# A change to a kernel

A Trainium2 kernel in Tile for eight cores. Each change is traced through the code before it is run; then its result is given, and at the end why.

## The inputs

From the reference program:

~~~python
D_MODEL = 1024
BATCH = 1
SEQ = 512
DEPTH = 1
N_META = 16
CHUNK = 64
N_PAD = CHUNK - N_META
GLA_HEADS = 4
GLA_DK = 128
GLA_DV = 256
GLA_KEY = GLA_HEADS * GLA_DK
GLA_VAL = GLA_HEADS * GLA_DV
GATE_RANK = 16
GATE_TAU = 16.0
SSM_WIDTH = D_MODEL
SSM_GROUP = 16
SSM_GROUPS = SSM_WIDTH // SSM_GROUP
SSM_STATE = 64
D_FF = 4 * D_MODEL
EPS = 1e-6
Q_END = GLA_KEY
K_END = Q_END + GLA_KEY
V_END = K_END + GLA_VAL
R_END = V_END + GLA_VAL
A_END = R_END + GATE_RANK
U_END = A_END + SSM_WIDTH
G1_END = U_END + D_MODEL
IN_WIDTH = G1_END + D_MODEL
kernel_name = "hybrid_gla_s5_gated_block"
~~~

The reference program's inputs, by name, type and shape, before any split over the cores:

~~~text
x: bfloat16 [1, 512, 1024]
meta_tokens: bfloat16 [16, 1024]
g_mix_pre: bfloat16 [1, 1024]
w_in: bfloat16 [1, 1024, 6160]
w_gate_up: bfloat16 [1, 16, 512]
b_gate: bfloat16 [1, 512]
gla_norm_g: bfloat16 [1, 4, 256]
w_o_gla: bfloat16 [1, 1024, 1024]
a_re: bfloat16 [1, 64, 64]
a_im: bfloat16 [1, 64, 64]
log_step: bfloat16 [1, 64]
b_re: bfloat16 [1, 64, 64, 16]
b_im: bfloat16 [1, 64, 64, 16]
c_re: bfloat16 [1, 64, 16, 64]
c_im: bfloat16 [1, 64, 16, 64]
d_skip: bfloat16 [1, 1024]
w_glu: bfloat16 [1, 1024, 2048]
b_glu: bfloat16 [1, 2048]
w_out: bfloat16 [1, 1024, 1024]
g_mix_post: bfloat16 [1, 1024]
g_ffn_pre: bfloat16 [1, 1024]
w_ff1: bfloat16 [1, 1024, 4096]
w_ff2: bfloat16 [1, 4096, 1024]
g_ffn_post: bfloat16 [1, 1024]
~~~

## The kernel

This version passes the check below.

~~~python
import math
import concourse.bass as bass
from concourse import mybir
from concourse.libnrt import PhysicalAddress, get_dma_mask_from_physical, logical_to_physical_core_id
P = 128
GROUPS = [list(range(8))]
ALL = ("core_a", "core_b", "hbm")
PAIR = ("core_a", "core_b")
def input_shard_spec():
    return {
        "x": (None, ALL, None),
        "w_gate_up": (None, None, PAIR),
        "b_gate": (None, PAIR),
        "gla_norm_g": (None, PAIR, "hbm"),
        "a_re": (None, ALL, None),
        "a_im": (None, ALL, None),
        "log_step": (None, ALL),
        "b_re": (None, ALL, None, None),
        "b_im": (None, ALL, None, None),
        "c_re": (None, ALL, None, None),
        "c_im": (None, ALL, None, None),
        "d_skip": (None, ALL),
        "w_ff1": (None, None, ALL),
        "w_ff2": (None, ALL, None),
    }
def kernel(tc, ins, outs):
    nc = tc.nc
    bf = mybir.dt.bfloat16
    f32 = mybir.dt.float32
    u16 = mybir.dt.uint16
    A = mybir.AluOpType
    AF = mybir.ActivationFunctionType
    X = mybir.AxisListType.X
    out = outs[0]
    V, S, G, T, SP = nc.vector, nc.scalar, nc.gpsimd, nc.tensor, nc.sync
    EPS = 1e-6
    TWO_PI = 2.0 * math.pi * (1.0 - 2.0e-7)
    MAGIC = 12582912.0
    def pos(s):
        return 2 * s if s < 4 else 15 - 2 * s
    with tc.sbuf_pool(name="sb", bufs=1) as pool, tc.psum_pool(name="ps", bufs=8) as pp:
        cnt = [0]
        def sb(shape, dt, name, tag=None):
            return pool.tile(shape, dt, name=name, tag=tag or name)
        def ps(shape=(P, 512), dt=f32, name=None):
            cnt[0] += 1
            return pp.tile(list(shape), dt, name=name or f"ps{cnt[0]}", tag="bank")
        ms_ctx = tc.manual_schedule(engines={mybir.EngineType.Activation, mybir.EngineType.DVE, mybir.EngineType.PE, mybir.EngineType.Pool, mybir.EngineType.SP})
        ms_ctx.__enter__()
        S.preload_act_table_set("natural_log_exp_and_others")
        def after(inst, dep, why):
            tc.add_manual_dep(inst.ins, dep.ins.name,
                              mybir.DependencyInfo(mybir.DependencyClass.Sync, mybir.DependencyReason.DATA), reason=why)
        xT = sb([P, 4, 8, 2, 64], bf, "xT")
        xTf = [xT[:, q].rearrange("p r k t -> p r (k t)") for q in range(4)]
        ga = sb([P, 8, 512], bf, "ga")
        orr = sb([P, 8, 2, 64], bf, "orr")
        orf = orr[:].rearrange("p r a t -> p r (a t)")
        zr_ = sb([P, 8, 64], bf, "zr_")
        yr = sb([P, 8, 64], bf, "yr")
        c_a = tc.collective(replica_groups=GROUPS, shared_outs=xTf + [ga[:], orf, zr_[:], yr[:]], sems=8)
        ca = c_a.__enter__()
        xo = sb([80, 1024], bf, "xo")
        SP.dma_start(out=xo[0:64], in_=ins["x"][0])
        S.dma_start(out=xo[64:80], in_=ins["meta_tokens"][:, :])
        prm = sb([32, P], bf, "prm")
        SP.dma_start(out=prm[24:32], in_=ins["g_mix_pre"][0].rearrange("(k p) -> k p", p=P))
        pid = SP.partition_id()
        head = pid // 2
        odd = pid % 2
        prm2 = sb([19, P], bf, "prm2")
        S.dma_start(out=prm[8:16].rearrange("g (f n) -> g f n", f=2), in_=ins["a_im"][0].unsqueeze(1).broadcast_to([8, 2, 64]))
        S.dma_start(out=prm[0:8].rearrange("g (f n) -> g f n", f=2), in_=ins["a_re"][0].unsqueeze(1).broadcast_to([8, 2, 64]))
        S.dma_start(out=prm[16:24].rearrange("g (s h) -> g s h", s=8), in_=ins["d_skip"][0].rearrange("(g h) -> g h", h=16).unsqueeze(1).broadcast_to([8, 8, 16]))
        ident = sb([P, P], bf, "ident")
        V.memset(ident[:], 0.0)
        G.affine_select(out=ident[:], in_=ident[:], pattern=[[-1, P]], compare_op=A.not_equal, fill=1.0, base=0, channel_multiplier=1)
        ls = sb([P, 8], bf, "ls")
        G.dma_start(out=ls[:], in_=ins["log_step"][0:1, :].broadcast_to([P, 8]))
        bb2 = sb([P, 2, 8, 16], bf, "bb2")
        bst, bsw = bb2[:, 0], bb2[:, 1]
        idx = sb([P, 84], f32, "idx")
        G.iota(idx[:, 0:9], pattern=[[1, 9]], base=0, channel_multiplier=0, allow_small_or_imprecise_dtypes=True)
        G.iota(idx[:, 9:17:2], pattern=[[-1, 4]], base=7, channel_multiplier=0, allow_small_or_imprecise_dtypes=True)
        G.iota(idx[:, 10:17:2], pattern=[[1, 4]], base=0, channel_multiplier=0, allow_small_or_imprecise_dtypes=True)
        G.iota(idx[:, 17:84], pattern=[[1, 67]], base=0, channel_multiplier=0, allow_small_or_imprecise_dtypes=True)
        bgr = sb([1, 128], bf, "bgr")
        G.dma_start(out=bgr[:], in_=ins["b_gate"][0:1, :])
        G.dma_start(out=prm2[16:17], in_=ins["gla_norm_g"][0])
        idp = sb([P, 8, 16], bf, "idp")
        for s_ in range(8):
            G.tensor_copy(idp[:, s_, :], ident[:, 16 * pos(s_):16 * pos(s_) + 16])
        def wload(name, start, n):
            t = sb([P, 8, n], bf, name)
            return t, SP.dma_start(out=t[:], in_=ins["w_in"][0, :, bass.ds(start, n)].rearrange("(k p) n -> p k n", p=P))
        wu, _ = wload("wu", pid * 128 + 3088, 128)
        wa = sb([P, 8, 2, 16], bf, "wa")
        SP.dma_start(out=wa[:, :, 0, :], in_=ins["w_in"][0, :, 3072:3088].rearrange("(k p) n -> p k n", p=P))
        cld = sb([P, 2, 2, 64], bf, "cld")
        SP.dma_start(out=cld[:, 0, 0, :], in_=ins["c_re"][0].rearrange("g h n -> (g h) n"))
        SP.dma_start(out=cld[:, 0, 1, :], in_=ins["c_im"][0].rearrange("g h n -> (g h) n"))
        wgu = sb([P, 128], bf, "wgu")
        SP.dma_start(out=wgu[:], in_=ins["w_gate_up"][0].unsqueeze(0).broadcast_to([8, 16, 128]))
        epst = sb([P, 1], f32, "epst")
        V.memset(epst[:], EPS)
        onesf = sb([P, 1], f32, "onesf")
        V.memset(onesf[:], 1.0)
        hpi = sb([P, 1], f32, "hpi")
        V.memset(hpi[:], TWO_PI / 4)
        ln2 = sb([P, 1], f32, "ln2")
        V.memset(ln2[:], math.log(2.0))
        ones = sb([P, P], bf, "ones")
        V.memset(ones[:], 1.0)
        sg = sb([P, 1], f32, "sg")
        V.memset(sg[0:64], -1.0)
        V.memset(sg[64:128], 1.0)
        nsg = sb([P, 2], f32, "nsg")
        for hf in range(2):
            for i, c in enumerate((1.0, TWO_PI)):
                V.memset(nsg[64 * hf:64 * hf + 64, i:i + 1], c * (1 - 2 * hf))
        rst = sb([P, 528], bf, "rst")
        V.memset(rst[:], 1.0)
        V.memset(rst[:, 0:1], 0.0)
        V.memset(rst[:, 16:528].rearrange("p (c t) -> p c t", t=64)[:, :, 0:1], 0.0)
        maskf = sb([P, 64], f32, "maskf")
        V.memset(maskf[:], 1.0)
        ipad = sb([P, 8, 240], bf, "ipad")
        bbpad = sb([P, 8, 48], bf, "bbpad")
        epad = sb([P, 8, 144], bf, "epad")
        sel = sb([P, 4, 64], bf, "sel")
        sT = sb([P, 4, P], bf, "sT")
        V.memset(sT[:], 0.0)
        V.memset(ipad[:], 0.0)
        mask = sb([P, 4, 64], u16, "mask")
        sq = sb([80, 1024], bf, "sq")
        ssx = sb([80, 2], f32, "ssx")
        S.activation(sq[:, 0:512], xo[:, 0:512], AF.Square, accum_out=ssx[:, 0:1])
        V.scalar_tensor_tensor(out=sq[:, 512:1024], in0=xo[:, 512:1024], scalar=1.0 / 1024, in1=xo[:, 512:1024], op0=A.mult, op1=A.mult, accum_out=ssx[:, 1:2])
        V.tensor_scalar(ssx[:, 1:2], ssx[:, 1:2], EPS, None, op0=A.add)
        V.memset(bbpad[:], 0.0)
        S.activation(ssx[:, 0:1], ssx[:, 0:1], AF.Ln, scale=1.0 / 1024, bias=ssx[:, 1:2])
        S.activation(ssx[:, 0:1], ssx[:, 0:1], AF.Exp, scale=-0.5)
        xn = sb([80, 1024], bf, "xn", "sq")
        ppm = ps((P, 32), bf)
        T.transpose(ppm[:], prm[:], ident[0:32, 0:32])
        prt = sb([P, 32], f32, "prt")
        ar, ai, dd, gpre = prt[:, 0:8], prt[:, 8:16], prt[:, 16:24], prt[:, 24:32]
        V.tensor_copy(prt[:], ppm[:])
        pxr = ps((P, 8, 64), bf)
        for k in range(8):
            T.transpose(pxr[:, k, :], xo[0:64, k * P:(k + 1) * P], ident[0:64, 0:64])
        xrT = sb([P, 8, 64], bf, "xrT")
        pw = ps()
        pt = [ps((P, 2, 80), bf) for q in range(4)]
        xs_ = sb([P, 8, 64], bf, "xs_")
        xTm = sb([P, 8, 16], bf, "xTm")
        for hf in range(2):
            V.tensor_scalar(xn[:, 512 * hf:512 * hf + 512], xo[:, 512 * hf:512 * hf + 512], ssx[:, 0:1], None, op0=A.mult)
            for q in (2 * hf, 2 * hf + 1):
                for j in range(2):
                    k = 2 * q + j
                    T.transpose(pt[q][:, j, :], xn[:, k * P:(k + 1) * P], ident[0:80, 0:80])
        def proj(w, n0=0, n=P):
            a_ = ps((n, 512))
            for k in range(8):
                T.matmul(a_[:], lhsT=w[:, k, n0:n0 + n], rhs=xT[:, k // 2, :, k % 2, :], start=(k == 0), stop=(k == 7))
            return a_
        def projm(w, n=P):
            a_ = ps((n, 16))
            for k in range(8):
                T.matmul(a_[:], lhsT=w[:, k, 0:n], rhs=xTm[:, k, :], start=(k == 0), stop=(k == 7))
            return a_
        def gather(dst, src, i):
            ca.remote_dma_broadcast_einops(dst, src, remote_sem=ca.sems[i], repeat="R p f -> S p R f")
            ca.wait_inc(ca.sems[i], 16, acquire=[dst])
        def a2a(dst, src, i):
            ca.remote_dma_broadcast_einops(dst, src, remote_sem=ca.sems[i], rearrange="R p S f -> S p R f")
            ca.wait_inc(ca.sems[i], 16, acquire=[dst])
        for q in range(4):
            evx = V.tensor_tensor(out=xs_[:, 2 * q:2 * q + 2], in0=pt[q][:, :, 0:64], in1=gpre[:, 2 * q:2 * q + 2].unsqueeze(2).broadcast_to([P, 2, 64]), op=A.mult)
            ca.remote_dma_broadcast_einops(xTf[q], xs_[:, 2 * q:2 * q + 2].rearrange("p k t -> p (k t)"), remote_sem=ca.sems[(0, 5, 6, 7)[q]], repeat="R p f -> S p R f")
        for q in range(4):
            ca.wait_inc(ca.sems[(0, 5, 6, 7)[q]], 16, acquire=[xTf[q]])
        V.tensor_copy(wa[:, :, 1, :], wa[:, :, 0, :])
        V.tensor_copy(ipad[:, :, 112:128], ident[:].rearrange("p (g h) -> p g h", h=16))
        wk, ldk = wload("wk", head * 128 + 512, 128)
        after(ldk, evx, "send the rows first")
        for hf, (n1, n2) in enumerate((("b_re", "b_im"), ("b_im", "b_re"))):
            r = slice(hf * 64, hf * 64 + 64)
            SP.dma_start(out=bb2[r, 0], in_=ins[n1][0].rearrange("g n h -> n g h"))
            SP.dma_start(out=bb2[r, 1], in_=ins[n2][0].rearrange("g n h -> n g h"))
        wv, _ = wload("wv", pid * 128 + 1024, 128)
        wr, _ = wload("wr", pid * 128 + 2048, 128)
        SP.dma_start(out=prm2[0:8], in_=ins["g_mix_post"][0].rearrange("(k p) -> k p", p=P))
        SP.dma_start(out=prm2[8:16], in_=ins["g_ffn_pre"][0].rearrange("(k p) -> k p", p=P))
        for i in range(2):
            SP.dma_start(out=prm2[17 + i:18 + i], in_=ins["b_glu"][0:1, bass.ds(pid * 128 + i * 1024, 128)])
        wq, _ = wload("wq", head * 128, 128)
        wzs, _ = wload("wzs", pid * 128 + 5136, 128)
        wzg, _ = wload("wzg", pid * 128 + 4112, 128)
        wglu = []
        for i in (1, 0):
            t = sb([P, 8, 128], bf, f"wglu{i}")
            SP.dma_start(out=t[:], in_=ins["w_glu"][0, :, bass.ds(pid * 128 + i * 1024, 128)].rearrange("(k p) n -> p k n", p=P))
            wglu.append(t)
        wo = sb([P, 8, 1024], bf, "wo")
        wout = sb([P, 8, 1024], bf, "wout")
        wf1 = sb([P, 8, 512], bf, "wf1")
        wf2 = [sb([P, 2, 1024], bf, f"wf2{i}") for i in range(2)]
        big = []
        for k in range(0, 8, 2):
            big.append((wo[:, k:k + 2, :], ins["w_o_gla"][0, k * P:(k + 2) * P, :].rearrange("(k p) n -> p k n", p=P)))
        for k in range(0, 8, 2):
            big.append((wout[:, k:k + 2, :], ins["w_out"][0, k * P:(k + 2) * P, :].rearrange("(k p) n -> p k n", p=P)))
        for k in range(0, 8, 4):
            big.append((wf1[:, k:k + 4, :], ins["w_ff1"][0, k * P:(k + 4) * P, :].rearrange("(k p) n -> p k n", p=P)))
        for k in range(0, 4, 2):
            big.append((wf2[k // 2][:], ins["w_ff2"][0, k * P:(k + 2) * P, :].rearrange("(k p) n -> p k n", p=P)))
        prev = []
        def run_loads(n, dep=None):
            for i in range(n):
                o_, i_ = big.pop(0)
                d = SP.dma_start(out=o_, in_=i_)
                if i == 0 and dep is not None:
                    after(d, dep, "exchange first")
                prev.append(d)
                if len(prev) > 2:
                    after(d, prev[-3], "pace weight loads")
        run_loads(4)
        ddg = sb([P, 8, P], bf, "ddg")
        G.tensor_tensor(out=ddg[:], in0=idp[:].rearrange("p t h -> p (t h)").unsqueeze(1).broadcast_to([P, 8, P]), in1=dd.unsqueeze(2).broadcast_to([P, 8, P]), op=A.mult)
        dt_ = sb([P, 8], f32, "dt_")
        S.activation(dt_[:], ls[:], AF.Exp)
        S.copy(xrT[:], pxr[:])
        x1 = sb([P, 8], f32, "adt")
        V.tensor_tensor(out=x1[:], in0=ar, in1=dt_[:], op=A.mult)
        th = sb([P, 8], f32, "th")
        V.scalar_tensor_tensor(out=th[:], in0=ai, scalar=1.0 / (2 * math.pi), in1=dt_[:], op0=A.mult, op1=A.mult)
        magx = sb([P, 8, 17], f32, "magx")
        V.tensor_tensor(out=magx[:], in0=idx[:, 0:17].unsqueeze(1).broadcast_to([P, 8, 17]),
                        in1=x1[:].unsqueeze(2).broadcast_to([P, 8, 17]), op=A.mult)
        S.activation(magx[:], magx[:], AF.Exp)
        S.preload_act_table_set("silu_and_others")
        def frac(dst, src, tmp):
            V.tensor_scalar(tmp, src, MAGIC, -MAGIC, op0=A.add, op1=A.add)
            V.tensor_tensor(out=dst, in0=src, in1=tmp, op=A.subtract)
        t8a = sb([P, 8], f32, "t8a")
        frac(th[:], th[:], t8a[:])
        ang = sb([P, 8, 17], f32, "ang")
        angt = sb([P, 8, 17], f32, "angt")
        th8 = sb([P, 8], f32, "th8")
        V.tensor_scalar(th8[:], th[:], 8.0, None, op0=A.mult)
        V.tensor_tensor(out=ang[:], in0=idx[:, 0:17].unsqueeze(1).broadcast_to([P, 8, 17]),
                        in1=th[:].unsqueeze(2).broadcast_to([P, 8, 17]), op=A.mult)
        V.tensor_scalar(t8a[:], th8[:], MAGIC, -MAGIC, op0=A.add, op1=A.add)
        V.tensor_scalar(angt[:], ang[:], MAGIC, -MAGIC, op0=A.add, op1=A.add)
        V.tensor_tensor(out=th8[:], in0=th8[:], in1=t8a[:], op=A.subtract)
        V.tensor_tensor(out=ang[:], in0=ang[:], in1=angt[:], op=A.subtract)
        V.scalar_tensor_tensor(out=angt[:], in0=ang[:], scalar=-1.0, in1=ang[:], op0=A.mult, op1=A.max)
        sin1 = sb([P, 8, 17], f32, "sin1")
        cos1 = sb([P, 8, 17], f32, "cos1")
        S.activation(sin1[:], ang[:], AF.Sin, scale=TWO_PI)
        S.activation(cos1[:], angt[:], AF.Sin, scale=-TWO_PI, bias=hpi[:])
        ang2 = sb([P, 8, 67], f32, "ang2")
        ang2t = sb([P, 8, 67], f32, "ang2t")
        G.tensor_tensor(out=ang2[:], in0=idx[:, 17:84].unsqueeze(1).broadcast_to([P, 8, 67]),
                        in1=th8[:].unsqueeze(2).broadcast_to([P, 8, 67]), op=A.mult)
        for q in range(4):
            V.tensor_tensor(out=xTm[:, 2 * q:2 * q + 2], in0=pt[q][:, :, 64:80], in1=gpre[:, 2 * q:2 * q + 2].unsqueeze(2).broadcast_to([P, 2, 16]), op=A.mult)
        V.tensor_scalar(ang2t[:], ang2[:], MAGIC, -MAGIC, op0=A.add, op1=A.add)
        V.tensor_tensor(out=ang2[:], in0=ang2[:], in1=ang2t[:], op=A.subtract)
        V.scalar_tensor_tensor(out=ang2t[:], in0=ang2[:], scalar=-1.0, in1=ang2[:], op0=A.mult, op1=A.max)
        G.tensor_copy(cld[:, 1, 0, :], cld[:, 0, 1, :])
        G.tensor_copy(cld[:, 1, 1, :], cld[:, 0, 0, :])
        G.tensor_scalar(wgu[:], wgu[:], -0.5, None, op0=A.mult)
        G.tensor_scalar(bgr[:], bgr[:], -1.0, None, op0=A.mult)
        d0 = sb([P, 8, 66], f32, "d0")
        G.tensor_copy(d0[:], magx[:, :, 8:9].broadcast_to([P, 8, 66]))
        G.memset(d0[:, :, 0:1], 0.0)
        ppm2 = ps((P, 19), bf)
        pc = ps((P, 2, P), bf)
        for i in range(3):
            T.matmul(pw[:], lhsT=ones[:], rhs=rst[:, 0:512], start=True, stop=True)
        pal, pu = ps(), ps()
        pmm = ps((P, 3, 16))
        def alow(dst, k, r):
            a = 32 * (k % 4)
            T.matmul(dst[a:a + 32], lhsT=wa[:, k].rearrange("p a b -> p (a b)"), rhs=r, start=(k < 4), stop=(k >= 4), skip_group_check=True)
        def meta(i, w):
            for k in range(8):
                T.matmul(pmm[:, i], lhsT=w[:, k, :], rhs=xTm[:, k, :], start=(k == 0), stop=(k == 7))
        for k in range(8):
            T.matmul(pu[:], lhsT=wu[:, k, :], rhs=xT[:, k // 2, :, k % 2, :], start=(k == 0), stop=(k == 7))
        meta(1, wu)
        for k in range(8):
            alow(pmm[:, 0], k, xTm[:, k, :])
        for k in range(8):
            alow(pal, k, xT[:, k // 2, :, k % 2, :])
        T.transpose(pc[:, 0, :], cld[:, 0].rearrange("p a b -> p (a b)"), ident[:])
        T.transpose(pc[:, 1, :], cld[:, 1].rearrange("p a b -> p (a b)"), ident[:])
        uall = sb([P, 528], bf, "uall")
        al = sb([P, 528], bf, "al")
        S.copy(uall[:, 16:528], pu[:])
        S.copy(uall[:, 0:16], pmm[:, 1])
        S.copy(al[:, 0:16], pmm[:, 0])
        S.copy(al[:, 16:528], pal[:])
        cst = sb([P, 2, 8, 16], bf, "cst")
        S.copy(cst[:].rearrange("p a g h -> p (a g h)"), pc[:].rearrange("p a b -> p (a b)"))
        sint = sb([P, 8, 67], f32, "sint")
        cost = sb([P, 8, 67], f32, "cost")
        S.activation(sint[:], ang2[:], AF.Sin, scale=nsg[:, 1:2])
        S.activation(cost[:], ang2t[:], AF.Sin, scale=-TWO_PI, bias=hpi[:])
        pr = sb([P, 8, 17], f32, "pr")
        pi = sb([P, 8, 17], f32, "pi")
        sq2 = sb([P, 2, 8], f32, "sq2")
        ari = prt[:, 0:16].rearrange("p (a g) -> p a g", a=2)
        V.tensor_tensor(out=sq2[:], in0=ari, in1=ari, op=A.mult)
        den = sb([P, 8], f32, "den")
        V.tensor_tensor(out=pr[:], in0=magx[:], in1=cos1[:], op=A.mult)
        V.tensor_tensor(out=den[:], in0=sq2[:, 0], in1=sq2[:, 1], op=A.add)
        V.tensor_tensor(out=pi[:], in0=magx[:], in1=sin1[:], op=A.mult)
        V.reciprocal(den[:], den[:])
        prb_ = sb([P, 8, 17], bf, "prb_")
        pis = sb([P, 8, 17], bf, "pis")
        V.tensor_copy(prb_[:], pr[:])
        mq = sb([P, 2, 2, 8], f32, "mq")
        V.tensor_tensor(out=mq[:, 0], in0=ari, in1=den[:].unsqueeze(1).broadcast_to([P, 2, 8]), op=A.mult)
        V.tensor_scalar(pis[:], pi[:], sg[:], None, op0=A.mult)
        V.tensor_scalar(mq[:, 1, 0], mq[:, 0, 1], sg[:], -1.0, op0=A.mult, op1=A.mult)
        V.tensor_scalar(mq[:, 1, 1], mq[:, 0, 0], sg[:], None, op0=A.mult)
        prx = sb([P, 8, 8, 16], bf, "prx")
        pix = sb([P, 8, 8, 16], bf, "pix")
        G.tensor_copy(pix[:], pis[:, :, 9:17].unsqueeze(3).broadcast_to([P, 8, 8, 16]))
        u2 = sb([P, 8, 66], bf, "u2")
        pu2 = [ps((P, 2, 66)) for i in range(4)]
        for g2 in range(2):
            for s_ in range(8):
                o_ = 112 - 16 * pos(s_)
                for i in range(4):
                    r_ = slice(32 * i, 32 * i + 32)
                    T.matmul(pu2[i][:, g2, :], lhsT=ipad[r_, 2 * i + g2, o_:o_ + P], rhs=uall[r_, s_::8], start=(s_ == 0), stop=(s_ == 7))
        pg, pgm = ps(), ps((P, 16))
        T.matmul(pgm[:], lhsT=bgr[:], rhs=ones[0:1, 0:16], start=True, stop=False)
        T.matmul(pgm[:], lhsT=wgu[:], rhs=al[:, 0:16], start=False, stop=True)
        T.matmul(pg[:], lhsT=bgr[:], rhs=ones[0:1, :].unsqueeze(1).broadcast_to([1, 4, P]), start=True, stop=False)
        T.matmul(pg[:], lhsT=wgu[:], rhs=al[:, 16:528], start=False, stop=True)
        pk = ps()
        for k in range(8):
            T.matmul(pk[:], lhsT=wk[:, k, :], rhs=xT[:, k // 2, :, k % 2, :], start=(k == 0), stop=(k == 7))
        meta(2, wk)
        pvt = proj(wv)
        zz = sb([P, 2, 8], f32, "zz")
        V.tensor_scalar(zz[:, 0], pr[:, :, 1], -1.0, None, op0=A.add)
        V.tensor_copy(zz[:, 1], pi[:, :, 1])
        pib = sb([P, 8, 9], bf, "pib")
        prs = sb([P, 8, 9], bf, "prs")
        for i in range(4):
            S.copy(u2[:, 2 * i:2 * i + 2, :], pu2[i][:])
        lg = sb([P, 528], f32, "lg")
        S.activation(lg[:, 0:16], pgm[:], AF.Abs)
        S.activation(lg[:, 16:528], pg[:], AF.Abs)
        S.copy(prx[:], prb_[:, :, 9:17].unsqueeze(3).broadcast_to([P, 8, 8, 16]))
        S.preload_act_table_set("natural_log_exp_and_others")
        G.tensor_copy(pib[:], pi[:, :, 0:9])
        V.tensor_scalar(prs[:], pr[:, :, 0:9], sg[:], -1.0, op0=A.mult, op1=A.mult)
        V.tensor_tensor(out=mq[:], in0=mq[:], in1=zz[:].unsqueeze(1).broadcast_to([P, 2, 2, 8]), op=A.mult)
        fri = sb([P, 2, 8], f32, "fri")
        V.tensor_tensor(out=fri[:], in0=mq[:, :, 0], in1=mq[:, :, 1], op=A.add)
        def b4a(t, n):
            return t.unsqueeze(3).broadcast_to([P, 8, n, 16])
        def b4b(t, n):
            return t.unsqueeze(2).broadcast_to([P, 8, n, 16])
        w1 = sb([P, 8, 9, 16], bf, "w1")
        w2 = sb([P, 8, 9, 16], bf, "w2")
        ew = epad[:].rearrange("p g (t h) -> p g t h", h=16)
        G.tensor_tensor(out=w1[:], in0=b4a(prs[:], 9), in1=b4b(cst[:, 0], 9), op=A.mult)
        c2 = sb([P, 8, 8, 16], bf, "c2")
        w3 = sb([P, 8, 8, 16], bf, "w3")
        w4 = sb([P, 8, 8, 16], bf, "w4")
        mn = sb([P, 528], f32, "mn")
        S.activation(lg[:], lg[:], AF.Exp, scale=-1.0)
        S.activation(lg[:], lg[:], AF.Ln, bias=onesf[:])
        bbst = sb([P, 8, 16], bf, "bbst")
        bbsw = sb([P, 8, 16], bf, "bbsw")
        t16 = sb([P, 2, 2, 8, 16], f32, "t16")
        V.tensor_tensor(out=t16[:, 0], in0=bb2[:], in1=fri[:, 0].unsqueeze(1).unsqueeze(3).broadcast_to([P, 2, 8, 16]), op=A.mult)
        V.tensor_tensor(out=t16[:, 1], in0=bb2[:], in1=fri[:, 1].unsqueeze(1).unsqueeze(3).broadcast_to([P, 2, 8, 16]), op=A.mult)
        V.tensor_tensor(out=bbst[:], in0=t16[:, 0, 0], in1=t16[:, 1, 1], op=A.add)
        V.tensor_tensor(out=bbsw[:], in0=t16[:, 0, 1], in1=t16[:, 1, 0], op=A.subtract)
        bl = sb([P, 8, 8, 16], bf, "bl")
        w5 = sb([P, 8, 8, 16], bf, "w5")
        w6 = sb([P, 8, 8, 16], bf, "w6")
        V.tensor_tensor(out=w2[:], in0=b4a(pib[:], 9), in1=b4b(cst[:, 1], 9), op=A.mult)
        G.tensor_tensor(out=ew, in0=w1[:], in1=w2[:], op=A.subtract)
        G.tensor_tensor(out=w3[:], in0=b4a(pis[:, :, 1:9], 8), in1=b4b(cst[:, 0], 8), op=A.mult)
        km = sb([P, 16], bf, "km")
        S.copy(km[:], pmm[:, 2])
        prt2 = sb([P, 19], f32, "prt2")
        V.tensor_tensor(out=w5[:], in0=prx[:], in1=b4b(bbst[:], 8), op=A.mult)
        V.tensor_tensor(out=w6[:], in0=pix[:], in1=b4b(bbsw[:], 8), op=A.mult)
        V.tensor_tensor(out=bl[:], in0=w5[:], in1=w6[:], op=A.add)
        V.tensor_copy(bbpad[:, :, 16:32], bbst[:])
        vT = sb([P, 512], bf, "vT", "sq")
        S.copy(vT[:], pvt[:])
        prr = ps()
        def rmm(k):
            T.matmul(prr[:], lhsT=wr[:, k, :], rhs=xT[:, k // 2, :, k % 2, :], start=(k == 0), stop=(k == 7))
        for k in range(5):
            rmm(k)
        T.transpose(ppm2[:], prm2[:], ident[0:19, 0:19])
        pb = ps((P, 8, P), bf)
        for g in range(8):
            T.transpose(pb[:, g, :], bl[:, g].rearrange("p s h -> p (s h)"), ident[:])
        bm = sb([P, 8, P], bf, "bm")
        S.copy(prt2[:], ppm2[:])
        S.copy(bm[:], pb[:])
        for k in range(5, 8):
            rmm(k)
        V.scalar_tensor_tensor(out=mn[:, 0:16], in0=pgm[:], scalar=0.0, in1=lg[:, 0:16], op0=A.max, op1=A.add)
        V.scalar_tensor_tensor(out=mn[:, 16:528], in0=pg[:], scalar=0.0, in1=lg[:, 16:528], op0=A.max, op1=A.add)
        bc = sb([P, 528], f32, "bc")
        V.tensor_tensor_scan(out=bc[:], data0=rst[:], data1=mn[:], initial=0.0, op0=A.mult, op1=A.add)
        bcm = bc[:, 16:528].rearrange("p (c t) -> p c t", t=64)
        df = sb([P, 528], f32, "df")
        V.tensor_tensor(out=df[:, 0:16], in0=bc[:, 0:16], in1=bc[:, 15:16].broadcast_to([P, 16]), op=A.subtract)
        V.tensor_tensor(out=df[:, 16:528].rearrange("p (c t) -> p c t", t=64), in0=bcm, in1=bcm[:, :, 32:33].broadcast_to([P, 8, 64]), op=A.subtract)
        gpost, gfpre, gn = prt2[:, 0:8], prt2[:, 8:16], prt2[:, 16:17]
        bga, bgb = prt2[:, 17:18], prt2[:, 18:19]
        cs = sb([P, 9], f32, "cs")
        cst_ = sb([P, 8], f32, "cst_")
        G.tensor_tensor(out=cst_[:], in0=bcm[:, :, 63], in1=bcm[:, :, 32], op=A.subtract)
        G.tensor_tensor(out=cs[:, 0:7], in0=cst_[:, 0:7], in1=bcm[:, 1:8, 32], op=A.add)
        G.tensor_copy(cs[:, 7:8], bcm[:, 0, 32:33])
        G.tensor_tensor(out=w4[:], in0=b4a(prb_[:, :, 1:9], 8), in1=b4b(cst[:, 1], 8), op=A.mult)
        for g4 in (slice(0, 4), slice(4, 8)):
            G.tensor_tensor(out=c2[:, g4], in0=w3[:, g4], in1=w4[:, g4], op=A.subtract)
        cosb = sb([P, 8, 64], bf, "cosb")
        sinb = sb([P, 8, 64], bf, "sinb")
        pvpm = ps((16, P))
        for k in range(8):
            T.matmul(pvpm[:], lhsT=xTm[:, k, :], rhs=wv[:, k, :], start=(k == 0), stop=(k == 7))
        pvp = ps((P, 4, P), bf)
        for m in range(4):
            T.transpose(pvp[:, m, :], vT[:, m * P:(m + 1) * P], ident[:])
        vvm = sb([16, P], bf, "vvm")
        S.copy(vvm[:], pvpm[:])
        vv = sb([P, 4, P], bf, "vv")
        S.copy(vv[:], pvp[:])
        pvl = []
        for gh in range(2):
            pv = ps((P, 4, 66))
            pvs = ps((P, 4, 66))
            for g in range(4 * gh, 4 * gh + 4):
                T.matmul(pv[:, g % 4, :], lhsT=bm[:, g, :], rhs=u2[:, g, :], start=True, stop=True)
            for g in range(4 * gh, 4 * gh + 4):
                for hf in range(2):
                    T.matmul(pvs[64 * hf:64 * hf + 64, g % 4, :], lhsT=bm[:, g, 64 - 64 * hf:128 - 64 * hf], rhs=u2[:, g, :], start=True, stop=True)
            pvl.append((pv, pvs))
        rot = sb([P, 8, 66], bf, "rot")
        rt = sb([P, 8, 66], bf, "rt")
        for gh in range(2):
            g4 = slice(4 * gh, 4 * gh + 4)
            V.tensor_tensor(out=rot[:, g4], in0=pvl[gh][0][:], in1=cost[:, g4, 0:66], op=A.mult)
            V.tensor_tensor(out=rt[:, g4], in0=pvl[gh][1][:], in1=sint[:, g4, 0:66], op=A.mult)
        ek = sb([P, 528], f32, "ek")
        eq = sb([P, 512], f32, "eq", "k0")
        S.activation(ek[:], df[:], AF.Exp, scale=1.0 / 16)
        S.activation(eq[:], df[:, 16:528], AF.Exp, scale=-1.0 / 16)
        S.activation(cs[:, 0:8], cs[:, 0:8], AF.Exp, scale=-1.0 / 16)
        S.copy(cosb[:], cost[:, :, 1:65])
        S.activation(sinb[:], sint[:, :, 1:65], AF.Copy, scale=nsg[:, 0:1])
        tm = sb([P, 8, P], bf, "tm")
        def tmat(gh):
            ptt = ps((P, 4, P))
            T.matmul(ptt[:].rearrange("p a b -> p (a b)"), lhsT=ident[:], rhs=ddg[:, 4 * gh:4 * gh + 4, :].rearrange("p a b -> p (a b)"), start=True, stop=False, skip_group_check=True)
            for g in range(4 * gh, 4 * gh + 4):
                for b, order in ((0, (0, 1, 2, 3)), (1, (3, 2, 1, 0))):
                    for a in order:
                        s_ = 7 - a if b else a
                        T.matmul(ptt[32 * a:32 * a + 32, g % 4, 16 * s_:], lhsT=bbpad[:, g, 16 - 16 * b:48 - 16 * b], rhs=epad[:, g, 0:P - 16 * s_],
                                 start=False, stop=(g % 4 == 3 and b == 1), skip_group_check=True)
            S.copy(tm[:, 4 * gh:4 * gh + 4, :], ptt[:])
        tmat(0)
        tmat(1)
        S.preload_act_table_set("gelu_apprx_tanh_and_others")
        pq = proj(wq)
        kTm = sb([P, 16], bf, "kTm")
        kT = sb([P, 512], bf, "kT")
        qT = sb([P, 512], bf, "qT")
        V.tensor_tensor(out=rot[:], in0=rot[:], in1=rt[:], op=A.add)
        ww = sb([P, 8, 66], bf, "ww")
        V.tensor_tensor_scan(out=ww[:].rearrange("p g c -> p (g c)"), data0=d0[:].rearrange("p g c -> p (g c)"),
                             data1=rot[:].rearrange("p g c -> p (g c)"), initial=0.0, op0=A.mult, op1=A.add)
        wc = sb([P, 8, 64], bf, "wc")
        wsn = sb([P, 8, 64], bf, "wsn")
        V.tensor_tensor(out=wc[:], in0=ww[:, :, 1:65], in1=cosb[:], op=A.mult)
        V.tensor_tensor(out=wsn[:], in0=ww[:, :, 1:65], in1=sinb[:], op=A.mult)
        V.tensor_tensor(out=kTm[:], in0=km[:], in1=ek[:, 0:16], op=A.mult)
        V.tensor_tensor(out=kT[:], in0=pk[:], in1=ek[:, 16:528], op=A.mult)
        V.scalar_tensor_tensor(out=qT[:], in0=pq[:], scalar=128.0 ** -0.5, in1=eq[:], op0=A.mult, op1=A.mult)
        nbg = sb([P, 1], f32, "nbg")
        V.tensor_scalar(nbg[:], bgb, -1.0, None, op0=A.mult)
        gnh = sb([P, 1], f32, "gnh")
        V.tensor_scalar(gnh[:], gn, 0.5, None, op0=A.mult)
        for hf in range(2):
            G.affine_select(out=maskf[hf * 64:hf * 64 + 64], in_=maskf[hf * 64:hf * 64 + 64], pattern=[[1, 64]],
                            compare_op=A.is_ge, fill=0.0, base=0, channel_multiplier=-1)
        G.memset(sel[:], 0.0)
        G.tensor_copy(mask[:], maskf[:].unsqueeze(1).broadcast_to([P, 4, 64]))
        py = ps((P, 4, P))
        for g in range(8):
            o_ = py[(g // 4) * 64:(g // 4) * 64 + 64, g % 4, :]
            T.matmul(o_, lhsT=u2[:, g, 2:66], rhs=tm[:, g, :], start=True, stop=False)
            T.matmul(o_, lhsT=wc[:, g, :], rhs=epad[:, g, 16:144], start=False, stop=False)
            T.matmul(o_, lhsT=wsn[:, g, :], rhs=c2[:, g].rearrange("p t h -> p (t h)"), start=False, stop=True)
        yg = sb([P, 8, 4, 16], bf, "yg")
        S.activation(yg[:].rearrange("p t g h -> p g t h"), py[:].rearrange("p g (t h) -> p g t h", h=16), AF.Gelu_apprx_tanh)
        pkt = ps((P, 5, P), bf)
        for m in range(4):
            T.transpose(pkt[:, m, :], kT[:, m * P:(m + 1) * P], ident[:])
        T.transpose(pkt[0:16, 4, :], kTm[:], ident[:])
        kt = sb([P, 4, P], bf, "kt", "wk")
        ktm = sb([16, P], bf, "ktm")
        V.tensor_copy(kt[:], pkt[:, 0:4, :])
        V.tensor_copy(ktm[:], pkt[0:16, 4, :])
        pzg = ps()
        for k in range(0, 1):
            T.matmul(pzg[:], lhsT=wzg[:, k, :], rhs=xT[:, k // 2, :, k % 2, :], start=(k == 0), stop=(k == 7))
        pyt = ps((P, 8, 64))
        for t in range(8):
            for g2 in range(2):
                h_ = slice(g2 * 64, g2 * 64 + 64)
                T.matmul(pyt[h_, t, :], lhsT=yg[h_, t].rearrange("p g h -> p (g h)"), rhs=ident[h_, h_], start=True, stop=True)
        gs = sb([P, 512], bf, "gs")
        evg = V.tensor_copy(gs[:].rearrange("p (c t) -> p t c", t=8), pyt[:])
        gather(ga[:], gs[:], 1)
        run_loads(2, evg)
        sil = sb([P, 512], f32, "sil", "k1")
        stb = sb([P, 8, P], bf, "stb", "ang2")
        ps0 = ps((P, P))
        T.matmul(ps0[:], lhsT=ktm[:], rhs=vvm[:], start=True, stop=True)
        stt = sb([P, 8, P], f32, "stt")
        psc = ps((P, 4, 64))
        for c in range(8):
            h_ = (c % 2) * 64
            T.matmul(psc[h_:h_ + 64, c // 2, :], lhsT=kT[:, c * 64:c * 64 + 64], rhs=qT[:, c * 64:c * 64 + 64], start=True, stop=True)
        for hf in range(2):
            h_ = slice(hf * 64, hf * 64 + 64)
            V.copy_predicated(out=sT[h_, :, hf * 64:hf * 64 + 64], mask=mask[h_], data=psc[h_])
        psts = []
        for par in range(2):
            pst = ps((P, 4, P))
            h_ = slice(par * 64, par * 64 + 64)
            for c2_ in range(4):
                T.matmul(pst[:, c2_, :], lhsT=kt[h_, c2_, :], rhs=vv[h_, c2_, :], start=True, stop=True)
            psts.append(pst)
        for k in range(1, 8):
            T.matmul(pzg[:], lhsT=wzg[:, k, :], rhs=xT[:, k // 2, :, k % 2, :], start=(k == 0), stop=(k == 7))
        S.activation(stb[:, 0, :], ps0[:], AF.Copy, scale=cs[:, 7:8])
        S.activation(sil[:], prr[:], AF.Tanh, scale=0.5)
        csr = cs[:, 0:8].rearrange("p (c two) -> p two c", two=2)
        for par in range(2):
            n = 4 - par
            V.tensor_tensor(out=stt[:, par:7:2, :], in0=psts[par][:, 0:n, :],
                            in1=csr[:, par, 0:n].unsqueeze(2).broadcast_to([P, n, P]), op=A.mult)
        for c in range(7):
            V.scalar_tensor_tensor(out=stb[:, c + 1, :], in0=stb[:, c, :], scalar=cs[:, c:c + 1], in1=stt[:, c, :], op0=A.mult, op1=A.add)
        V.scalar_tensor_tensor(out=sil[:], in0=sil[:], scalar=1.0, in1=prr[:], op0=A.add, op1=A.mult)
        tzg = sb([P, 512], f32, "tzg", "k2")
        zs_ = sb([P, 512], bf, "zs_")
        S.activation(tzg[:], pzg[:], AF.Tanh, scale=0.5)
        S.preload_act_table_set("natural_log_exp_and_others")
        V.tensor_scalar(zs_[:], tzg[:], 1.0, None, op0=A.add)
        a2a(zr_[:], zs_[:].rearrange("p (s t) -> p s t", t=64), 3)
        tb = sb([P, 512], f32, "tb", "k0")
        tzs = sb([P, 512], f32, "tzs", "mn")
        gph = sb([P, 8, 64], f32, "gph", "ang2t")
        V.tensor_scalar(gph[:], gpost.unsqueeze(2).broadcast_to([P, 8, 64]), 0.5, None, op0=A.mult)
        pzs = proj(wzs)
        hv = [slice(0, 256), slice(256, 512)]
        for h_ in hv:
            S.activation(tzs[:, h_], pzs[:, h_], AF.Exp, scale=-1.0)
        po = [ps((P, 4, 64)) for i in range(2)]
        for m in range(4):
            pom = po[m // 2][:].rearrange("p c t -> p (c t)")
            T.matmul(pom[:, (m % 2) * P:(m % 2 + 1) * P], lhsT=vv[:, m, :], rhs=sT[:, m, :], start=(m % 2 == 0), stop=False, skip_group_check=True)
            for c in (2 * m, 2 * m + 1):
                T.matmul(po[m // 2][:, c % 4, :], lhsT=stb[:, c, :], rhs=qT[:, c * 64:c * 64 + 64], start=False, stop=(c % 4 == 3), skip_group_check=True)
        osq = sb([P, 512], bf, "osq")
        for hf in range(2):
            S.activation(osq[:, hf * 256:hf * 256 + 256], po[hf][:].rearrange("p c t -> p (c t)"), AF.Square)
        om = sb([P, 8, 2, 64], bf, "om", "rt")
        pB = ps()
        for k in range(3):
            T.matmul(pB[:], lhsT=wglu[0][:, k, :], rhs=ga[:, k, :], start=(k == 0), stop=False)
        pss = ps()
        T.matmul(pss[:], lhsT=ones[:], rhs=osq[:], start=True, stop=True)
        for k in range(3, 8):
            T.matmul(pB[:], lhsT=wglu[0][:, k, :], rhs=ga[:, k, :], start=False, stop=(k == 7))
        for hf in (1, 0):
            c4 = slice(4 * hf, 4 * hf + 4)
            V.scalar_tensor_tensor(out=om[:, c4, 0, :], in0=sil[:, hf * 256:hf * 256 + 256].rearrange("p (s t) -> p s t", t=64), scalar=gnh[:],
                                   in1=po[hf][:], op0=A.mult, op1=A.mult)
        evo = S.copy(om[:, :, 1, :], pss[:].rearrange("p (s t) -> p s t", t=64))
        for h_ in hv:
            S.activation(tzs[:, h_], tzs[:, h_], AF.Ln, bias=onesf[:])
        a2a(orf, om[:].rearrange("p s a t -> p s (a t)"), 2)
        run_loads(2, evo)
        pA = ps()
        for k in range(8):
            T.matmul(pA[:], lhsT=wglu[1][:, k, :], rhs=ga[:, k, :], start=(k == 0), stop=(k == 7))
        for h_ in hv:
            S.activation(tb[:, h_], pB[:, h_], AF.Exp, scale=-1.0, bias=nbg[:])
            S.activation(tb[:, h_], tb[:, h_], AF.Ln, bias=onesf[:])
        so = sb([P, 4, 64], f32, "so")
        V.tensor_tensor(out=so[:], in0=orr[:, 0::2, 1, :], in1=orr[:, 1::2, 1, :], op=A.add)
        S.activation(so[:], so[:], AF.Ln, scale=1.0 / 256, bias=epst[:])
        for h_ in hv:
            V.tensor_tensor(out=tb[:, h_], in0=tzs[:, h_], in1=tb[:, h_], op=A.add)
        ys = sb([P, 512], bf, "ys")
        ro = sb([P, 4, 64], bf, "ro")
        S.activation(ro[:], so[:], AF.Exp, scale=-0.5)
        for h_ in hv:
            S.activation(tb[:, h_], tb[:, h_], AF.Exp, scale=-1.0, bias=ln2[:])
        on = sb([P, 4, 2, 64], bf, "on", "w4")
        V.tensor_tensor(out=on[:], in0=orr[:, :, 0, :].rearrange("p (h w) t -> p h w t", w=2),
                        in1=ro[:].unsqueeze(2).broadcast_to([P, 4, 2, 64]), op=A.mult)
        for h_ in hv:
            evy = V.scalar_tensor_tensor(out=ys[:, h_], in0=pA[:, h_], scalar=bga, in1=tb[:, h_], op0=A.add, op1=A.mult)
        a2a(yr[:], ys[:].rearrange("p (s t) -> p s t", t=64), 4)
        run_loads(3, evy)
        c_a.__exit__(None, None, None)
        pw1 = ps()
        for i in range(3):
            T.matmul(pw1[:], lhsT=ident[:], rhs=wo[:, 0, 0:512], start=True, stop=True)
        m1 = sb([P, 8, 64], f32, "m1", "lg")
        mx = sb([P, 8, 64], bf, "mx", "w3")
        for hf in range(2):
            pY = ps((P, 4, 64))
            j4 = slice(4 * hf, 4 * hf + 4)
            h2 = slice(2 * hf, 2 * hf + 2)
            for j in range(4 * hf, 4 * hf + 4):
                for k in range(8):
                    T.matmul(pY[:, j % 4, :], lhsT=wo[:, k, j * P:(j + 1) * P], rhs=on[:, k // 2, k % 2, :], start=(k == 0), stop=(k == 7))
            V.tensor_tensor(out=m1[:, j4], in0=zr_[:, j4], in1=pY[:], op=A.mult)
            V.tensor_tensor(out=mx[:, j4], in0=m1[:, j4], in1=yr[:, j4], op=A.add)
        identf = sb([P, P], f32, "identf")
        V.tensor_copy(identf[:], ident[:])
        j16 = sb([P, 16], f32, "j16")
        V.tensor_reduce(out=j16[:], in_=identf[:].rearrange("p (r j) -> p j r", j=16), axis=X, op=A.add)
        for q in range(4):
            V.tensor_copy(sel[:, q, q::4], j16[:])
        t32 = sb([P, 32], f32, "t32")
        V.tensor_reduce(out=t32[:], in_=identf[:].rearrange("p (t q) -> p t q", q=4), axis=X, op=A.add)
        pairm = sb([P, 32, 4], f32, "pairm")
        V.tensor_copy(pairm[:], t32[:].unsqueeze(2).broadcast_to([P, 32, 4]))
        ha4 = sb([P, 4, 8, 2, 64], bf, "ha4", "xT")
        ha = [ha4[:, i] for i in range(4)]
        haf = [t.rearrange("p r j t -> p r (j t)") for t in ha]
        rp = [sb([P, 1024], bf, f"rp{m}", t) for m, t in enumerate(("wglu0", "wglu1", "wr"))]
        rp3 = [sb([P, 512], bf, f"rp3{i}", t) for i, t in enumerate(("wv", "wzs"))]
        wof = wo[:].rearrange("p k n -> p (k n)")
        parts = (P, 64, 64)
        oa = [wof[0:parts[i], i * 2048:(i + 1) * 2048].rearrange("p (r f) -> p r f", r=8) for i in range(3)]
        c_b = tc.collective(replica_groups=GROUPS, shared_outs=haf + [r[:] for r in rp + rp3] + oa, sems=12)
        cb = c_b.__enter__()
        pM = [ps((P, 4, 64)) for i in range(2)]
        for k4 in range(2):
            for j in range(8):
                for k in range(4 * k4, 4 * k4 + 4):
                    T.matmul(pM[j // 4][:, j % 4, :], lhsT=wout[:, k, j * P:(j + 1) * P], rhs=mx[:, k, :], start=(k == 0 and j % 4 == 0), stop=(k == 7), skip_group_check=True)
        sqt = sb([P, 8, 64], bf, "sqt", "w1")
        pMg = sb([P, 8, 64], f32, "pMg", "df")
        pS = ps((P, 64))
        for hf in range(2):
            j4 = slice(4 * hf, 4 * hf + 4)
            S.activation(sqt[:, j4], pM[hf][:], AF.Square)
            V.tensor_tensor(out=pMg[:, j4], in0=pM[hf][:], in1=gph[:, j4], op=A.mult)
            for j in range(4 * hf, 4 * hf + 4):
                T.matmul(pS[:], lhsT=ones[:], rhs=sqt[:, j, :], start=(j == 0), stop=(j == 7))
        for k in range(2):
            V.tensor_scalar(wf1[:, k, :], wf1[:, k, :], gfpre[:, k:k + 1], None, op0=A.mult)
        rsm = sb([P, 64], f32, "rsm")
        S.activation(rsm[:], pS[:], AF.Ln, scale=0.25 / 1024, bias=epst[:])
        S.activation(rsm[:], rsm[:], AF.Exp, scale=-0.5)
        for k in range(4, 8):
            S.activation(wf1[:, k, :], wf1[:, k, :], AF.Copy, scale=gfpre[:, k:k + 1])
        hT = sb([P, 8, 64], bf, "hT", "w2")
        for q in range(4):
            j2 = slice(2 * q, 2 * q + 2)
            V.tensor_tensor(out=pMg[:, j2], in0=pMg[:, j2], in1=rsm[:].unsqueeze(1).broadcast_to([P, 2, 64]), op=A.mult)
            evh = V.tensor_tensor(out=hT[:, j2], in0=pMg[:, j2], in1=xrT[:, j2], op=A.add)
            cb.remote_dma_broadcast_einops(haf[q], hT[:, j2].rearrange("p j t -> p (j t)"), remote_sem=cb.sems[q], repeat="R p f -> S p R f")
        for q in range(4):
            cb.wait_inc(cb.sems[q], 16, acquire=[haf[q]])
        run_loads(1, evh)
        gfpost = sb([P, 256], bf, "gfpost")
        for q in range(4):
            SP.dma_start(out=gfpost[q::4, :], in_=ins["g_ffn_post"][0:1, q * 256:(q + 1) * 256].broadcast_to([32, 256]))
        for k in range(2, 4):
            V.tensor_scalar(wf1[:, k, :], wf1[:, k, :], gfpre[:, k:k + 1], None, op0=A.mult)
        pw2 = ps()
        pH = [ps((64, 512)) for i in range(2)]
        def own(q):
            for j in (2 * q, 2 * q + 1):
                T.matmul(pH[j // 4][:, (j % 4) * P:(j % 4 + 1) * P], lhsT=hT[:, j, :], rhs=ident[:], start=True, stop=True)
        for q, n in ((0, 2), (1, 1), (2, 1)):
            for i in range(n):
                T.matmul(pw2[:], lhsT=ident[:], rhs=wf1[:, 0, :], start=True, stop=True)
            own(q)
        act = sb([P, 4, 4, 8, 16], bf, "act")
        rl = [sb([P, 512], bf, f"rl{i}", f"k{i + 1}") for i in range(2)]
        pfs = [ps() for f in range(4)]
        def ff1(f, q):
            for j in range(2):
                T.matmul(pfs[f][:], lhsT=wf1[:, 2 * q + j, f * P:(f + 1) * P], rhs=ha[q][:, :, j, :], start=(q == 0 and j == 0), stop=(q == 3 and j == 1))
        for f in range(4):
            ff1(f, 0)
        own(3)
        hnat = sb([64, 1024], bf, "hnat", "w6")
        S.copy(hnat[:, 0:512], pH[0][:])
        V.tensor_copy(hnat[:, 512:1024], pH[1][:])
        hscr = nc.dram_tensor("hscr", [64, 1024], bf, kind="Internal")
        SP.dma_start(out=hscr[:, :], in_=hnat[:])
        hrow = [sb([n, 256], bf, f"hrow{i}", t) for i, (n, t) in enumerate(zip(parts, ("ek", "bc", "eq_")))]
        for i in range(3):
            t0 = (0, 32, 48)[i]
            SP.dma_start(out=hrow[i][:], in_=hscr[t0:t0 + parts[i] // 4, :].flatten().rearrange("(p f) -> p f", f=256))
        ssf = sb([P, 3], f32, "ssf")
        V.memset(ssf[:], 1.0)
        for f in range(4):
            ff1(f, 1)
        for f in range(4):
            ff1(f, 2)
            ff1(f, 3)
        for f in range(4):
            r_ = rl[f % 2]
            S.activation(r_[:], pfs[f][:], AF.Relu)
            rv = r_[:].rearrange("p (s m j) -> p m s j", m=4, j=16)
            V.tensor_tensor(out=act[:, f], in0=rv, in1=rv, op=A.mult)
        sqo = [sb([n, 256], bf, f"sqo{i}", t) for i, (n, t) in enumerate(zip(parts, ("kT", "qT", "wc")))]
        for i in range(3):
            S.activation(sqo[i][:], hrow[i][:], AF.Square, accum_out=ssf[0:parts[i], i:i + 1])
        pair = pairm[:].rearrange("p a b -> p (a b)")
        part = sb([P, 3, 1024], bf, "part", "wout")
        part3 = [sb([P, 512], bf, f"part3{i}", t) for i, t in enumerate(("uall", "ww"))]
        pF = [None] * 3
        of = [sb([n, 256], f32, f"of{i}", t) for i, (n, t) in enumerate(zip(parts, ("rot", "rt", "d0")))]
        ob = [sb([n, 256], bf, f"ob{i}", t) for i, (n, t) in enumerate(zip(parts, ("cosb", "sinb", "gs")))]
        rsf = [sb([n, 2], f32, f"rsf{i}") for i, n in enumerate(parts)]
        r2 = sb([P, 3, 3], f32, "r2")
        def ff2(m):
            cols = ((0, 512), (512, 256), (768, 256)) if m == 3 else ((0, 512), (512, 512))
            acc = [ps((P, dn)) for d0_, dn in cols]
            def mm(i, f):
                d0_, dn = cols[i]
                T.matmul(acc[i][:], lhsT=act[:, f, m].rearrange("p s j -> p (s j)"), rhs=wf2[f // 2][:, f % 2, d0_:d0_ + dn], start=(f == 0), stop=(f == 3))
            for f in range(3 if m == 0 else 0):
                for i in range(2):
                    mm(i, f)
            for i, (d0_, dn) in enumerate(cols):
                for f in range(3 if m == 0 else 0, 4):
                    if m == 3 and i == 0 and f == 2:
                        total(0)
                    mm(i, f)
                if m < 3:
                    (S.copy if d0_ == 512 else V.tensor_copy)(part[:, m, d0_:d0_ + dn], acc[i][:])
                    continue
                if i == 0:
                    scale(0)
                (S.copy if d0_ == 512 else V.tensor_copy)(part3[i > 0][:, d0_ % 512:d0_ % 512 + dn], acc[i][:])
                if i != 1:
                    h_ = i // 2
                    cb.remote_dma_broadcast_einops(rp3[h_][:], part3[h_][:], remote_sem=cb.sems[7 + 4 * h_], rearrange="R (S j) f -> S (R j) f", sizes={"j": 16})
            if m < 3:
                cb.remote_dma_broadcast_einops(rp[m][:], part[:, m, :], remote_sem=cb.sems[4 + m], rearrange="R (S j) f -> S (R j) f", sizes={"j": 16})
                cb.wait_inc(cb.sems[4 + m], 16, acquire=[rp[m][:]])
            else:
                finish(0)
                cb.wait_inc(cb.sems[7], 16, acquire=[rp3[0][:]])
                cb.wait_inc(cb.sems[11], 16, acquire=[rp3[1][:]])
        def total(i):
            n = parts[i]
            pF[i] = ps((n, 256))
            ms = ((0, 1), (2,), (3,))[i]
            for q in range(4):
                for a, m in enumerate(ms):
                    T.matmul(pF[i][64 * a:64 * a + 64], lhsT=sel[:, q, :], rhs=rp[m][:, q * 256:(q + 1) * 256] if m < 3 else rp3[q // 2][:, q % 2 * 256:q % 2 * 256 + 256],
                             start=(q == 0), stop=(q == 3), skip_group_check=True)
            S.activation(sqo[i][:], pF[i][:], AF.Square, accum_out=rsf[i][:, 1:2])
            V.tensor_tensor(out=of[i][:], in0=pF[i][:], in1=gfpost[0:n], op=A.mult)
        def scale(i):
            n = parts[i]
            pSS = ps((n, 1))
            T.matmul(pSS[:], lhsT=pair[0:n, 0:n], rhs=rsf[i][:, 1:2], start=True, stop=True)
            S.activation(rsf[i][:, 0:1], pSS[:], AF.Ln, scale=r2[0:n, 1, i:i + 1], bias=epst[0:n])
            S.activation(rsf[i][:, 0:1], rsf[i][:, 0:1], AF.Exp, scale=-0.5, bias=r2[0:n, 2, i:i + 1])
        def finish(i):
            V.scalar_tensor_tensor(out=ob[i][:], in0=of[i][:], scalar=rsf[i][:, 0:1], in1=hrow[i][:], op0=A.mult, op1=A.add)
        ff2(0)
        pHS = ps((P, 3))
        T.matmul(pHS[:], lhsT=pair, rhs=ssf[:], start=True, stop=True)
        V.tensor_scalar(r2[:, 0], pHS[:], 1.0 / 1024, EPS, op0=A.mult, op1=A.add)
        S.activation(r2[:, 2], r2[:, 0], AF.Ln)
        V.tensor_scalar(r2[:, 2], r2[:, 2], -1.0, None, op0=A.mult)
        V.reciprocal(r2[:, 0], r2[:, 0])
        V.scalar_tensor_tensor(out=r2[:, 1], in0=r2[:, 0], scalar=1.0 / 1024, in1=r2[:, 0], op0=A.mult, op1=A.mult)
        ff2(1)
        ff2(2)
        ff2(3)
        for i in (1, 2):
            total(i)
            scale(i)
            finish(i)
        of_ = out[0].rearrange("t d -> (t d)").rearrange("(r n) -> r n", r=8)
        for arm in tc.SwitchCoreId([mybir.EngineType.Pool, mybir.EngineType.SP, mybir.EngineType.Activation]):
            rank = arm.logical % 8
            dst = logical_to_physical_core_id(arm.logical - rank, arm.node_id_4)
            to = PhysicalAddress.from_phys(dst, node_id=arm.node_id_4)
            if rank:
                for i in range(3):
                    cb.remote_dma(oa[i][:, rank, :], ob[i][:], remote_sem=cb.sems[8 + i], pid=to.pnc, routing_id=to.rid,
                                  dma_engine_mask=get_dma_mask_from_physical(arm.pa.phys, dst))
            else:
                n = 0
                for r in range(1, 8):
                    src = logical_to_physical_core_id(arm.logical + r, arm.node_id_4)
                    n += bin(get_dma_mask_from_physical(src, dst)).count("1")
                def rows(i):
                    t0 = (0, 32, 48)[i] * 1024
                    return of_[:, t0:t0 + parts[i] * 256].rearrange("r (p f) -> p r f", f=256)
                for i in range(2):
                    SP.dma_start(out=rows(i)[:, 0, :], in_=ob[i][:])
                for i in range(3):
                    cb.wait_inc(cb.sems[8 + i], n, acquire=[oa[i]])
                for i in range(3):
                    SP.dma_start(out=rows(i)[:, 1:8, :], in_=oa[i][:, 1:8, :])
                S.dma_start(out=rows(2)[:, 0, :], in_=ob[2][:])
        c_b.__exit__(None, None, None)
        ms_ctx.__exit__(None, None, None)
~~~

## The check

Each version is built for the chip and then run in the instruction-level simulator with its race detector on. The run must end, and the outputs must be finite and agree with the reference within bounds. A version can fail by a data race, a semaphore race, a deadlock, NaN or inf, wrong values, a read of memory that it has not written, or a refusal by the build. The simulator fills memory that was never written with NaN and refuses most reads of bytes that still belong to an earlier tile. Tile gives a tile its slot at its first write; tiles of one tag take their slots in the order in which the code first writes them, while other ready work may be reordered; a deadlock over slots is found when the kernel is built.

## Change 1, to the kernel above

~~~diff
--- before.py
+++ after.py
@@ -348,7 +348,10 @@
         for k in range(8):
             T.matmul(pk[:], lhsT=wk[:, k, :], rhs=xT[:, k // 2, :, k % 2, :], start=(k == 0), stop=(k == 7))
         meta(2, wk)
-        pvt = proj(wv)
+        pvt = ps((P, 4, P))
+        for m in range(4):
+            for k in range(8):
+                T.matmul(pvt[:, m, :], lhsT=xT[:, k // 2, 2 * m:2 * m + 2, k % 2, :], rhs=wv[:, k, :], start=(k == 0), stop=(k == 7))
         zz = sb([P, 2, 8], f32, "zz")
         V.tensor_scalar(zz[:, 0], pr[:, :, 1], -1.0, None, op0=A.add)
         V.tensor_copy(zz[:, 1], pi[:, :, 1])
@@ -400,8 +403,8 @@
         V.tensor_tensor(out=w6[:], in0=pix[:], in1=b4b(bbsw[:], 8), op=A.mult)
         V.tensor_tensor(out=bl[:], in0=w5[:], in1=w6[:], op=A.add)
         V.tensor_copy(bbpad[:, :, 16:32], bbst[:])
-        vT = sb([P, 512], bf, "vT", "sq")
-        S.copy(vT[:], pvt[:])
+        vv = sb([P, 4, P], bf, "vv")
+        S.copy(vv[:], pvt[:])
         prr = ps()
         def rmm(k):
             T.matmul(prr[:], lhsT=wr[:, k, :], rhs=xT[:, k // 2, :, k % 2, :], start=(k == 0), stop=(k == 7))
@@ -439,13 +442,8 @@
         pvpm = ps((16, P))
         for k in range(8):
             T.matmul(pvpm[:], lhsT=xTm[:, k, :], rhs=wv[:, k, :], start=(k == 0), stop=(k == 7))
-        pvp = ps((P, 4, P), bf)
-        for m in range(4):
-            T.transpose(pvp[:, m, :], vT[:, m * P:(m + 1) * P], ident[:])
         vvm = sb([16, P], bf, "vvm")
         S.copy(vvm[:], pvpm[:])
-        vv = sb([P, 4, P], bf, "vv")
-        S.copy(vv[:], pvp[:])
         pvl = []
         for gh in range(2):
             pv = ps((P, 4, 66))
~~~

### Trace

1. The hunks in order.
   - Hunk 1: `pvt = proj(wv)` (one `[128,512]` bank, wv stationary, xT moving) becomes `pvt = ps((P, 4, P))`, with 4 x 8 matmuls, xT stationary and wv moving.
   - Hunk 2: `vT` (tag "sq") and its copy go; `vv` under its own tag "vv" is written from `pvt`.
   - Hunk 3: bank tile `pvp`, its four transposes, and the later `vv` tile and copy go. `vvm` stays.

2. Shapes of the new matmul. `xT` is `[P, 4, 8, 2, 64]`, indexed p, q, r, k, t. `xT[:, k // 2, 2*m:2*m+2, k % 2, :]` gives `[P, 2, 64]`, steps 128 and 1, so 128 stationary columns. `wv[:, k, :]` is `[P, 128]`. Output `pvt[:, m, :]` is `[128, 128]` f32. Contraction is over the 128 rows of feature block k on both sides.

3. Is a two-level stationary pattern legal? The partition comes from dim 0 alone and later dims are element steps, and the Trainium skill's SBUF page states that for all compute engines. The run stays within one row: m=3 reads r=6,7, ending at r index 7 of 8. Elsewhere the code flattens stationary operands, as `yg[h_, t].rearrange("p g h -> p (g h)")`, but there the dims merge. Here 128 and 64 do not merge, so a flattened AP would not help. A multi-dim stationary AP does not appear in the printed kernel: `wa[:, k].rearrange(...)` and `act[:, f, m].rearrange("p s j -> p (s j)")` need checking. `act` is `[P,4,4,8,16]`, so `act[:, f, m]` is contiguous. Does a builder check demand a 2-D lhsT? The printed lines show none; the moving side uses `[P, 8, 64]` against a `[n,512]` output, so free dims are counted by size there. The encoding carries up to four dims, so hardware permits it. FWL wants a constant column step, but that mode is chosen by the compiler. This remains the least proven operand.

4. Values. In the old path, pvt[n, token], with token order r*64+t; transposing block m gives tokens 128m to 128m+127 on partitions, n on columns. New: partition = (r-2m)*64+t, column n. These are the same `vv[token, m, n]`. Old rounding passed through bf16 `vT` and an exact transpose; new rounding is one bf16 copy. Same values.

5. Accumulation groups. Four groups share one bank, each `start=(k == 0)`, m outermost. Group m=0 runs k=0..7 and closes before m=1 starts. m=1's start clears the bits of the whole bank but not the data; columns 0..127 hold finished sums and receive no further matmul. m=3, k=7 ends the last. Only one group is open at once. `pu2` and `pv` do likewise with sequential columns.

6. Bank slots. Size is 4*128*4 = 2048 bytes, one bank. The tag "bank" has 8 slots in order of first write. `pvt` keeps its place and its last reader is still an ACT copy at the same place. Removing `pvp` shifts later tiles one place earlier in the order of first write. Does the shift deadlock? If slots were reused in strict order, each later tile would wait for the release of a set tile, and candidates would now need an older eighth predecessor.

7. Run that. Sequence near there: ppm2, pc, pal, pu, pmm, pu2 x4, pgm/pg, pk, pvt, prr, pb, pvpm, (pvp), pv, pvs, pv, pvs, ptt, ptt, pq. Before pv x4, long-lived tiles are pk (read at `kT`), prr (read at `sil`). The others, pvt, ppm2, pb, pvpm, pg, pgm, are released by S or V reads issued earlier: `vv` copy, `prt2` copy, `bm` copy, `vvm` copy, `mn`. Live at pv: pk, prr, plus four, then two ptt: eight. Formerly pvp was also released by `vv` before pv. Removing a short-lived tile only lowers demand, and any freed slot serves.

8. Readers of `vv`: `T.matmul(pst[:, c2_, :], ... rhs=vv[h_, c2_, :]` and `lhsT=vv[:, m, :]`, both after the new copy. Tag "vv" has a single tile. Tag "sq" now holds `sq` and `xn` only; no later tile names "sq" in the code, so no reader loses a writer.

9. Ordering of inputs. `wv` loads by SP DMA, and xT by `ca.wait_inc(... acquire=[xTf[q]])`, ahead of hunk 1; Tile tracks both. Tag "xT" is rewritten by `ha4` after all xT readers, and "wv" by `rp3` after `pvpm`. The new reads precede both. The copy moving `[128,512]` f32 to `vv` on ACT has identical shape `[P,4,P]`.

10. Removed waits: PE no longer waits on `vT`, and ACT no longer on `pvp`; both only served deleted data. Riskiest access is the two-level stationary AP, closed by its element-step form `xT[:, k // 2, 2 * m:2 * m + 2, k % 2, :]` staying within the row. The forecast is a pass, with the remaining chance on a build refusal of that operand.

Verdict before the run: it passes the check (chance of passing: 85 in 100).

### Result

The version was refused by the build.

~~~text
AssertionError: matmul: the stationary operand (lhsT) lowers to [[4096, 128], [128, 2], [1, 64]], which must be a [K, M] pattern with exactly one free dimension (got 3 dims including the partition dim); slice or rearrange lhsT so its free dims merge (the compiler back end: "RHS AP can only have one free dimension")
~~~

## Trying a fix

The build refuses a stationary operand that lowers to [[4096, 128], [128, 2], [1, 64]]. 4096 is the row of `xT`, 4 * 8 * 2 * 64 elements, over 128 partitions. The slice `2 * m:2 * m + 2` takes two ranks at step 128, each with 64 tokens at step 1. Between them lies the other k block, so 128 is not 64 and the dims cannot merge. Step 3 of the trace saw this shape but took it for legal. The fault is the lhsT of change 1's new `pvt` matmul; `wv` and the output are sound, and the other printed lhsT slices merge or have one free dim. A repair must give each matmul one rank's 64 tokens and put odd ranks on partitions 64 to 127. Splitting here needs no packed copy of `xT` and restores no transpose.

~~~diff
--- before.py
+++ after.py
@@ -350,7 +350,8 @@
         meta(2, wk)
         pvt = ps((P, 4, P))
-        for m in range(4):
+        for r in range(8):
+            o_ = pvt[(r % 2) * 64:(r % 2) * 64 + 64, r // 2, :]
             for k in range(8):
-                T.matmul(pvt[:, m, :], lhsT=xT[:, k // 2, 2 * m:2 * m + 2, k % 2, :], rhs=wv[:, k, :], start=(k == 0), stop=(k == 7))
+                T.matmul(o_, lhsT=xT[:, k // 2, r, k % 2, :], rhs=wv[:, k, :], start=(k == 0), stop=(k == 7))
         zz = sb([P, 2, 8], f32, "zz")
         V.tensor_scalar(zz[:, 0], pr[:, :, 1], -1.0, None, op0=A.add)
~~~

Each lhsT is now `[P, 64]` with one free dim. Rank r lands on partitions 64 * (r % 2) of block r // 2, the token order `vv` had. Each group of eight closes before the next starts, and a start clears only bits, so finished sums stay; `py` already accumulates into 64-partition halves of one bank. The count rises from 32 to 64 matmuls, and no tile is added. The remaining risk is a fault the refusal hid, such as bank slots after `pvp` went; demand there only fell. Chance of passing: 91 in 100.

The patched version passed the check.

The run confirms that one-free-dim operands pass and that the split groups and the shift in bank slots hold in the check; the patched version was not run on a chip. The patch cures the fault, for the check. It keeps the direct product and gives up only the 128-token stationary operand, so twice as many matmuls fill `pvt`. It adds no wait, and the printed code shows no other place to mend. The section above says what a repair must do, but the split is only one repair: a packed copy of `xT`, with the two ranks side by side, would also give the stationary operand one free dim.

## Why change 1 failed

The deciding rule comes from the builder's assertion, which quotes the compiler back end: a stationary operand has exactly one free dim. Before the change `proj(wv)` took `w[:, k, n0:n0 + n]`, a slice of `wv`, as its stationary operand, one run of columns, and the `xT` view with two free dims served only as `rhs`. Exchanging the two operands put that kind of view where the rule applies.

On a chip. The build refuses this version, so no program exists and nothing reaches a chip.

The trace in hindsight. Step 3 went wrong. It found the right operand and worked out that "128 and 64 do not merge", but from the four dims of the encoding it concluded that "hardware permits it", and step 10 then called the access "closed" because it stays within the row. The rule on partitions tells where the later dims of a pattern land; how many free dims the stationary operand may have is a separate question. The step argued from the moving side, `rhs=xT[:, k // 2, :, k % 2, :]`, and from the absence of a printed check. What the code did show: stationary operands in the passing kernel reduce to one free dim, as `xTm[:, k, :]`, `bm[:, g, :]` and the merged `act[:, f, m].rearrange("p s j -> p (s j)")`, while the two-dim `xT` view appears only as `rhs`. That contrast was a warning, not proof.

Step 6's "an older eighth predecessor" can concern only the first eight bank tiles after `pvp`; for tiles further on, `pvp` is not among the last eight. Step 7's list is wrong at its start, because it follows the `ps()` calls and not the first writes: `pu`, `pmm` and `pal` are written before `pc`, and `ppm2` is first written by its transpose between `prr` and `pb`. Its conclusion is not affected, since `ppm2` is released by the `prt2` copy, which the code issues before the first `pv`, and the patched version was built without a deadlock. Steps 4 and 5 hold. Step 10 named the operand as riskiest but gave it too little weight.

To carry over. When a change swaps matmul operands, lower the new `lhsT` to its step and count pairs and check that its free dims merge into one, since a pattern accepted as `rhs` may be refused as the stationary operand.
